# A change to a kernel

A Trainium2 kernel in raw Bass. Each change is traced through the code before it is run; then its result is given, and at the end why.

## The inputs

From the reference program:

~~~python
D_MODEL = 1024
BATCH = 1
SEQ = 256
DEPTH = 1
HGRN_EXPAND = 128
HGRN_WIDTH = D_MODEL
HGRN_HEADS = HGRN_WIDTH // HGRN_EXPAND
HGRN_HEAD_V = HGRN_WIDTH // HGRN_HEADS
HGRN_CHUNK = 16
POOL_WINDOWS = (2, 4, 8, 16)
POOL_GROUPS = len(POOL_WINDOWS)
POOL_WIDTH = D_MODEL
POOL_GROUP_DIM = POOL_WIDTH // POOL_GROUPS
D_FF = 4 * D_MODEL
IN_COLS = 4 * HGRN_WIDTH + POOL_WIDTH + 2 * D_MODEL
DEEPNORM_ALPHA = (2.0 * DEPTH) ** 0.25
DEEPNORM_BETA = (8.0 * DEPTH) ** -0.25
LN_EPS = 1e-5
RMS_EPS = 1e-6
N_MEM = 256
EPS = 1e-6
NEG = -1e30
ROPE_THETA = 10000.0
MOBA_HEADS = 8
MOBA_HD = 64
MOBA_WIDTH = MOBA_HEADS * MOBA_HD
MOBA_BLOCK = 256
MOBA_TOPK = 3
Q_CHUNK = 128
GMLP_GROUPS = 8
GMLP_GD = 64
GMLP_WIDTH = GMLP_GROUPS * GMLP_GD
GMLP_CHUNK = 128
N_BRANCH = 2
IN_COLS_2 = 3 * MOBA_WIDTH + 2 * GMLP_WIDTH + N_BRANCH * D_MODEL
XA_HEADS = 4
XA_HD = 128
XA_WIDTH = XA_HEADS * XA_HD
PEER_HEADS = 8
PEER_NKEYS = 128
PEER_N = PEER_NKEYS * PEER_NKEYS
PEER_DQ = 256
def setup_inputs(seed=0):
    out = dict(first_inputs(seed))
    for name, value in second_inputs(seed + 1).items():
        if name != "x":
            out[name + "_2"] = value
    return out
def setup_inputs(seed=0):
    import zlib
    import numpy as np
    out = dict(_drawn_inputs(seed))
    spreads = {}
    factors = {'lb_logits': 3.216,
     'hgrn_norm_g': 3.805,
     'norm_mix_g_2': 4.353,
     'gmlp_norm_g_2': 6.915,
     'norm_xa_g_2': 8.0,
     'norm_mem_g_2': 8.0,
     'norm_ffn_g_2': 27.84,
     'final_g_2': 31.91}
    for name, (base, spread) in spreads.items():
        noise = np.random.default_rng([zlib.crc32(name.encode()), seed]).standard_normal(out[name].shape)
        drawn = base * np.exp(spread * noise) if base else spread * noise
        out[name] = __import__('jax').numpy.asarray(drawn.astype(out[name].dtype))
    for name, factor in factors.items():
        out[name] = (out[name] * factor).astype(out[name].dtype)
    return out
~~~

## The kernel

This version passes the check below. Parts that the changes do not touch are left out, as marked.

~~~python
from contextlib import ExitStack
import numpy as np
import concourse.bass as bass
import concourse.mybir as mybir
P = 128
T = 256
MT = T // P
D = 1024
DC = D // P
HEADS = 8
CH = 16
NCH = T // CH
# ... lines 13 to 16 left out
XH, XHD = 4, 128
# ... lines 18 to 27 left out
AX = mybir.AxisListType.X
STAGES = [
    ("f", 4, 4), ("q", 4, 4), ("i", 4, 0), ("pv", 4, 4), ("og", 4, 4), ("ga", 4, 4), ("gb", 4, 4),
    ("pool", 1, 4), ("wa", 4, 4), ("wo", 4, 0), ("xka", 1, 1), ("up", 16, 16), ("down", 16, 0),
    ("xv", 2, 2), ("xkb", 1, 1), ("q2", 2, 2), ("k2", 2, 2), ("v2", 2, 2), ("gu", 2, 2), ("gv", 2, 2),
# ... lines 33 to 38 stand in the diff
    BLOCK[_n], RING[_n], GROUPS[_n] = _b, _r, (_nb, _ng)
    _b, _r = _b + _nb, _r + _ng
NBLOCKS = _b
WIDE, WBLOCKS = {}, {}
_w = 0
for _n, _k in [("i", 2), ("wo", 2), ("down", 8), ("wo2", 2), ("xo", 1)]:
    WIDE[_n], WBLOCKS[_n] = _w, _k
    _w += 4
def half_end(b, h=1):
    return 2 * b + h + 1
def group_end(stage, j):
    nb, ng = GROUPS[stage]
    if ng < nb:
        return half_end(BLOCK[stage] + (nb // ng) * (j + 1) - 1)
    per = ng // nb
    return half_end(BLOCK[stage] + j // per, 1 if per == 1 else (j % per) * 2 // per)
# ... lines 55 to 66 left out
VEC = {n: 8 * i for i, n in enumerate(
# ... lines 68 to 80 left out
class Steps:
    def __init__(self, eng, sem):
        self.eng, self.sem, self.n, self.dyn = eng, sem, 0, 0
        self.met = None
    def do(self, ins):
        ins.then_inc(self.sem, 1)
        self.n += 1
    def sync(self):
        self.wait(self.sem, self.dyn + self.n)
    def wait(self, sem, value):
        if self.met and not isinstance(value, int):
            value = self.eng.to_reg(value)
            self.eng.wait_ge(*self.met)
        self.eng.wait_ge(sem, value)
# ... lines 95 to 113 left out
def build(nc, weights, vecs, consts, xT, x, mem, rows, gws, gbs, subkeys, experts, out):
    ctx = ExitStack()
    with ctx:
# ... lines 117 to 126 left out
        def unit(name, u, shape, dt=F32, off=0):
            size = int(np.prod(shape[1:])) * 4
            o = BASE + SMALL + u * UB + off
            assert o + size <= BASE + SMALL + 24 * UB
            return nc.alloc_sbuf_tensor_at(name, shape, dt, offset=o)
        def sem(name):
            return ctx.enter_context(nc.semaphore(name))
# ... lines 134 to 145 left out
        opA, opB = pair("opA", 8, DC), pair("opB", 10, DC)
        both_C = unit("both_C", 12, [P, 2, DC, T], F32R)
        opC = both_C[:, 0, :, :], both_C[:, 1, :, :]
        XF = unit("XF", 14, [P, DC, T])
        Q = unit("Q", 14, [P, HEADS, T])
        FK = unit("FK", 15, [P, HEADS, T])
        KE = unit("KE", 16, [P, HEADS, T])
        G = unit("G", 17, [P, HEADS, T])
        EG = unit("EG", 18, [P, HEADS, T])
        KI = unit("KI", 19, [P, HEADS, T])
        VN = unit("VN", 10, [P, MT, HEADS, P])
        K2 = unit("K2", 15, [P, HEADS, T // QUAD, PAIR])
        K3 = unit("K3", 15, [P, HEADS, MT, QUAD], off=4096)
        KB = unit("KB", 17, [P, HEADS, P], off=4096)
        KN = unit("KN", 17, [P, HEADS, P])
        Q2 = unit("Q2", 18, [P, HEADS, T // QUAD, PAIR])
        Q3 = unit("Q3", 18, [P, HEADS, MT, QUAD], off=4096)
# ... lines 163 to 169 stand in the diff
        GA = unit("GA", 19, [P, DC, T])
        GB = unit("GB", 16, [P, DC, T])
        SQ = unit("SQ", 20, [P, MT, HEADS, P])
        ON = unit("ON", 17, [P, MT, HEADS, P])
        MB = unit("MB", 14, [P, DC, T])
        AM = unit("AM", 18, [P, 4, 2, T])
        MEM = unit("MEM", 21, [P, MT, D])
        XR = unit("XR", 23, [P, MT, D])
        LNR = unit("LNR", 22, [P, 2, D])
# ... lines 179 to 184 left out
        VX = unit("VX", 8, [P, MT, XH * XHD], off=4096)
        XN = unit("XN", 21, [P, MT, D])
# ... lines 187 to 190 left out
        V2 = unit("V2", 17, [P, MT, 512])
        GU = unit("GU", 17, [P, 4, T], off=4096)
        GV = unit("GV", 18, [P, MT, 512])
# ... lines 194 to 270 left out
        psum = ctx.enter_context(nc.psum_tensor("ps", [P, 8, 512], F32))
        def bank(r):
            return psum[:, r % 2, :]
# ... lines 274 to 293 left out
        def wait_query(eng, j, m):
            if m:
                eng.wait_ge(gemm_done, half_end(PQ0 + j))
            else:
                eng.wait_ge(half_done, 5 + j)
# ... lines 299 to 302 left out
        first_in, gemm_done = sem("first_in"), sem("gemm_done")
# ... lines 304 to 312 left out
        dve_step, act_step, pool_step = sem("dve_step"), sem("act_step"), sem("pool_step")
# ... lines 314 to 317 left out
        o_done, sq_done, o_var, o_std = sem("o_done"), sem("sq_done"), sem("o_var"), sem("o_std")
        on_ready, o_ready, pooled_ready, m_ready = (
            sem("on_ready"), sem("o_ready"), sem("pooled_ready"), sem("m_ready"))
# ... lines 321 to 337 left out
        pq_in = {j: sem(f"pq_in{j}") for j in PQW}
        dot_done, gelu_done, coef_ready, dg_ready, up_done = (
            sem("dot_done"), sem("gelu_done"), sem("coef_ready"), sem("dg_ready"), sem("up_done"))
        fin_x, fin_sq, fin_ms, fin_sd, fin_r, fin_y, fin_z, stored = (
# ... lines 342 to 348 stand in the diff
        def wait_drained(eng, stage, j):
            r = RING[stage] + j
            eng.wait_ge(drained[r % 2], r // 2 + 2)
        def wide(eng, stage, n):
            eng.wait_ge(gemm_done, half_end(BLOCK[stage] + WBLOCKS[stage] * (n // 2 + 1) - 1))
            return psum[:, 4 + n, :]
        def wait_wide(eng, stage, n):
            eng.wait_ge(wide_drained, WIDE[stage] + n)
        def wait_stage(eng, stage, n):
            for j in range(max(0, n - 2), n):
                wait_drained(eng, stage, j)
        def has_hi(eng, name, j):
            eng.wait_ge(split_hi, SPLIT[name] + j + 1)
        def has_lo(eng, name, j):
            eng.wait_ge(split_lo, SPLIT[name] + j + 1)
        def two(op, j):
            return op[0][:, 2 * j:2 * j + 2, :], op[1][:, 2 * j:2 * j + 2, :]
        def batch(eng, name, j=0):
            a = AUX[name] + j
            eng.wait_ge(aux_done, a + 1)
            return aux_bank(name, j)
        def drain_aux(ins, name, j=0):
            ins.then_inc(aux_drained[(AUX[name] + j) % 2], 1)
        def wait_aux(eng, name, j=0):
            a = AUX[name] + j
            eng.wait_ge(aux_drained[a % 2], a // 2 + 1)
# ... lines 375 to 387 left out
        def wait_row(eng, it, k):
            if not isinstance(it, int):
                n = LOOPED[0] * TOPK + k
                eng.wait_ge(row_in[UNIT_OF[n]], (it - LOOPED[0]) * 16 + 16 * NTH[n])
                return R[UNIT_OF[n]]
            n = it * TOPK + k
            eng.wait_ge(row_in[UNIT_OF[n]], 16 * NTH[n])
# ... lines 395 to 399 left out
        def _(sp):
            def load_x(h):
                sp.dma_start(XF[:, 4 * h:4 * h + 4, :], xT[:, 4 * h:4 * h + 4, :]).then_inc(x_in[h], 16)
            def load(b, s, after=None):
                if after is not None:
                    sp.wait_ge(gemm_done, after)
# ... lines 406 to 446 left out
        def _(pe):
            def take(s, ready):
                pe.wait_ge(lo_ready, ready)
                return w_hi[s], w_lo[s]
            def free_bank(r):
                pe.wait_ge(drained[r % 2], r // 2 + 1)
            def parts(w, op):
                return ((w[0], op[1]), (w[1], op[0]), (w[0], op[0]))
            def across(dst, w, op, ks, first=True, last=True, k0=0):
                for c in range(2):
                    for i in ks:
                        for n, (a, b) in enumerate(parts(w, op)):
                            mm = pe.matmul(dst[:, c * T:(c + 1) * T], a[:, i, c * P:(c + 1) * P],
# ... lines 460 to 462 left out
                                           skip_group_check=True)
                return mm
            def down(dst, w, op, ks, first=True, last=True, k0=0):
                for m in range(MT):
                    for i in ks:
                        for n, (a, b) in enumerate(parts(w, op)):
                            mm = pe.matmul(dst[:, m * 256:(m + 1) * 256],
# ... lines 470 to 472 left out
                                           skip_group_check=True)
                return mm
            def halves_of(kind, dst, s, op, ready, need=None, first=True, last=True, k0=0, mid=None):
                for h in range(2):
                    if mid and h == 1:
                        mid()
                    w = take(s, ready + h)
                    if need:
                        has_lo(pe, *need[h])
                    kind(dst, w, op, range(4 * h, 4 * h + 4), first and h == 0, last and h == 1, k0
                         ).then_inc(gemm_done, 1)
            def one(stage, j, op, kind, need=None, mid=None):
# ... lines 485 to 490 stand in the diff
                w = raw[b % 4] if j < 2 else PQW[j]
                for h in hs:
                    if h == 0:
                        free_bank(r)
# ... lines 495 to 497 left out
                    for c in range(2):
                        for k in range(4 * h, 4 * h + 4):
                            mm = pe.matmul(bank(r)[:, c * P:(c + 1) * P], w[:, k, c * P:(c + 1) * P],
                                           H4[:, k, m * P:(m + 1) * P], start=(c == 0 and k == 0),
                                           stop=(k == 7), skip_group_check=True)
                    if m:
                        mm.then_inc(gemm_done, 1)
# ... lines 505 to 516 left out
            def wide_groups(stage, op, name=None, mid=None):
                for g in range(2):
                    if mid and g == 1:
                        mid()
                    for k in range(WBLOCKS[stage]):
                        b = BLOCK[stage] + WBLOCKS[stage] * g + k
                        for h in range(2):
# ... lines 524 to 526 left out
                            for m in range(MT):
                                for i in (2 * h, 2 * h + 1):
                                    for n, (a, o) in enumerate(parts(w, op)):
                                        mm = pe.matmul(
# ... lines 531 to 534 left out
                                            skip_group_check=True)
# ... lines 536 to 538 left out
                            mm.then_inc(gemm_done, 1)
            def first_of(name):
                return ((name, 1), (name, 3))
            def halves(stage, j, op, kind, need=None):
                b = BLOCK[stage] + j
                for h in range(2):
# ... lines 545 to 549 left out
                    kind(bank(r), w, op, range(4 * h, 4 * h + 4), k0=-4 * h).then_inc(gemm_done, 1)
# ... lines 551 to 570 left out
            for p in range(4):
# ... lines 572 to 577 left out
                if p % 2:
                    mm.then_inc(gemm_done, 1)
# ... lines 580 to 601 left out
            def cross(n):
                m, q = n // 2, n % 2
                dst = free_aux(*cross_batch(n))
                for h in range(4):
                    hh, t = 4 * q + h, slice(m * P, (m + 1) * P)
                    pe.matmul(dst[:, h * P:(h + 1) * P], KE[:, hh, t], Q[:, hh, t], start=True, stop=True)
                    for k in range(2):
                        pe.matmul(dst[QUAD * k:QUAD * k + PAIR,
                                      h * P + QUAD * k + PAIR:h * P + QUAD * (k + 1)],
                                  K2[:, hh, 2 * m + k, :], Q2[:, hh, 2 * m + k, :], start=True, stop=True,
                                  skip_group_check=True)
# ... lines 613 to 623 left out
            def outputs(m):
# ... lines 625 to 628 left out
                for h in range(HEADS):
                    dst = psum[:, 4 + 2 * m + h // 4, (h % 4) * P:(h % 4 + 1) * P]
                    mm = pe.matmul(dst, PT[:, m, h, :], VN[:, m, h, :], start=(h % 4 == 0), stop=True,
                                   skip_group_check=True)
                if m:
                    for h in range(HEADS):
                        dst = psum[:, 6 + h // 4, (h % 4) * P:(h % 4 + 1) * P]
                        mm = pe.matmul(dst, QB[:, h, :], S[:, h, :], start=False, stop=True,
                                       skip_group_check=True)
                mm.then_inc(o_done, 1)
            def outputs_turn(j):
                if j == 0:
                    pe.wait_ge(on_ready, 1)
                to_across("oT", ON_, j)
            ON_ = ON[:, :, :, :].rearrange("p m h d -> p m (h d)")
            one("pv", 0, opA, across)
            one("pv", 1, opA, across)
            scores(0)
            scores(1)
            one("pv", 2, opA, across)
            scores(2)
            scores(3)
# ... lines 651 to 666 stand in the diff
                one("ga", j, opA, across)
            outputs_turn(0)
            outputs_turn(1)
            one("ga", 3, opA, across)
            outputs_turn(2)
            outputs_turn(3)
            for j in range(4):
                one("gb", j, opA, across)
            def pool_groups(h):
                b = BLOCK["pool"]
                w = take(b % 4, half_end(b, h))
                for g in (2 * h, 2 * h + 1):
                    has_lo(pe, "pooled", g)
                    r = RING["pool"] + g
                    free_bank(r)
                    mm = across(bank(r), w, opB, range(2 * g, 2 * g + 2))
                mm.then_inc(gemm_done, 1)
            pool_groups(0)
            pool_groups(1)
            one("wa", 0, opC, across, first_of("o"))
# ... lines 687 to 705 left out
            def up_block(s, ready, need=None):
                dst = up_banks(s)
                for h in range(2):
                    w_up, w_down = take((b0 + s) % 4, ready + h)
                    if need:
                        has_lo(pe, *need[h])
                    for c in range(2):
                        for k in range(4 * h, 4 * h + 4):
                            pe.matmul(dst[:, c, :], w_up[:, k, c * P:(c + 1) * P], both_C[:, :, k, :],
                                      start=(k == 0), stop=False, skip_group_check=True)
                            mm = pe.matmul(dst[:, c, 0:T], w_down[:, k, c * P:(c + 1) * P], both_C[:, 0, k, :],
                                           start=False, stop=(k == 7), skip_group_check=True)
                    mm.then_inc(gemm_done, 1)
            for s in range(4):
                free_bank(r0 + s)
                up_block(s, half_end(b0 + s, 0), first_of("ln1") if s == 0 else None)
            with pe.Fori(1, 4) as i:
                for s in range(4):
                    pe.wait_ge(drained[(r0 + s) % 2], i * 2 + ((r0 + s) // 2 + 1))
                    up_block(s, i * 8 + half_end(b0 + s, 0))
# ... lines 726 to 732 stand in the diff
                    to_across("h2T", XN, j)
            one("xkb", 0, opB, across, mid=turn_mixed)
            one("q2", 0, opC, across, first_of("h2"))
            one("q2", 1, opC, across)
# ... lines 737 to 743 stand in the diff
                else:
                    pe.wait_ge(quad_read, 2)
                for part in range(2):
                    for h in range(4):
                        rw = slice(32 * h, 32 * h + 32)
                        dst = psum[:, 4 + h, :]
                        mm = pe.matmul(dst[:, 0:P], QR[rw, a, part, 0:P], KR[rw, a, part, 0:P],
                                       start=(part == 0), stop=(part == 1), skip_group_check=True)
                        mm = pe.matmul(dst[:, P:3 * P], QR[rw, a, part, P:T], KR[rw, a, part, :],
                                       start=False, stop=(part == 1), skip_group_check=True)
                mm.then_inc(quad_done, 1)
            def att_turn(a):
                pe.wait_ge(att_p, a + 1)
                for h in range(4):
                    for n in range(3):
                        mm = pe.transpose(psum[:, 4 + h, n * P:(n + 1) * P],
                                          AS[:, h, n * P:(n + 1) * P], ident)
                mm.then_inc(quad_done, 1)
            def att_values(a):
                pe.wait_ge(att_t, a + 1)
                if a == 0:
                    wait_stage(pe, "v2", 2)
                dst = free_aux(f"pv{a}")
                for h in range(4):
# ... lines 768 to 770 left out
                    pe.matmul(o, V2[:, 0, vs], ATT[:, h, 0:T], start=True, stop=False,
                              skip_group_check=True)
                    mm = pe.matmul(o[:, P:T], V2[:, 1, vs], ATT[:, h, T:3 * P], start=False,
                                   stop=True, skip_group_check=True)
                mm.then_inc(aux_done, 1)
            def spatial(n):
                dst = free_aux("z", n)
                for c in range(2):
                    for m in range(MT):
                        for half in range(2):
                            g = 2 * (2 * n + c) + half
                            mm = pe.matmul(dst[64 * half:64 * half + 64,
                                               (c * MT + m) * P:(c * MT + m + 1) * P],
                                           GV[:, m, g * 64:(g + 1) * 64], WS[:, g, :],
                                           start=True, stop=True, skip_group_check=True)
                mm.then_inc(aux_done, 1)
            att_scores(0)
# ... lines 788 to 796 stand in the diff
            att_turn(1)
            one("ga2", 2, opC, across)
            att_values(1)
            one("ga2", 3, opC, across)
            one("gb2", 0, opC, across)
            one("gb2", 1, opC, across)
# ... lines 803 to 806 left out
            one("gb2", 2, opC, across)
            one("gb2", 3, opC, across)
            for j in range(2):
                halves("ma", j, AT, across, "at")
            for j in range(2):
                halves("gm", j, GM, across, "gm")
            def side_half(stage, op, g, m, k, h):
                nk = WBLOCKS[stage]
                b = BLOCK[stage] + nk * g + k
                w = take(b % 4, half_end(b, h))
                for i in (2 * h, 2 * h + 1):
                    for n, (a, o) in enumerate(parts(w, op)):
                        mm = pe.matmul(psum[:, 4 + 2 * m + g, :], o[:, 4 * k + i, m * P:(m + 1) * P],
# ... lines 820 to 822 left out
                                       skip_group_check=True)
                if m:
                    mm.then_inc(gemm_done, 1)
# ... lines 826 to 831 left out
            def both_sides(stage, op, name):
                nk = WBLOCKS[stage]
                for k in range(nk):
                    b = BLOCK[stage] + k
                    for h in range(2):
                        w = take(b % 4, half_end(b, h))
                        has_lo(pe, name, 2 * k + h)
                        for m in range(MT):
                            for i in (2 * h, 2 * h + 1):
                                for n, (a, o) in enumerate(parts(w, op)):
                                    mm = pe.matmul(psum[:, 4 + 2 * m, :], o[:, 4 * k + i, m * P:(m + 1) * P],
# ... lines 843 to 845 left out
                                                   skip_group_check=True)
                        mm.then_inc(gemm_done, 1)
# ... lines 848 to 854 left out
            def cross_query(m, pieces):
                r = RING["xq"] + m
                for k, h in pieces:
# ... lines 858 to 868 left out
                    if m:
                        mm.then_inc(gemm_done, 1)
# ... lines 871 to 890 left out
            def cross_values(m):
                wait_stage(pe, "xv", 2)
# ... lines 893 to 945 left out
            def sums(it, g):
                m = it // 8
                pe.wait_ge(dg_ready, 8 * it + g + 1)
                for k in range(*PICKS[it][g]):
                    rows_ = wait_row(pe, it, k)
                    for n in range(2):
                        mm = pe.matmul(psum[:, 4 + 2 * m + n, :], DIAG[:, k, :],
                                       rows_[:, D + n * 512:D + (n + 1) * 512],
                                       start=(it % 8 == 0 and k == 0), stop=True,
                                       skip_group_check=True)
# ... lines 956 to 994 left out
        def _(act):
            st = Steps(act, act_step)
            def upper(s, in_at, halves_=(0, 1)):
                for h in halves_:
                    act.wait_ge(raw_ready[s], in_at)
                    act.activation(w_hi[s][:, 4 * h:4 * h + 4, :], raw[s][:, 4 * h:4 * h + 4, :],
                                   ACT.Copy).then_inc(hi_ready, 1)
# ... lines 1002 to 1005 left out
            for h in range(2):
                ks = slice(4 * h, 4 * h + 4)
                act.wait_ge(x_in[h], 16)
                act.activation(opA[0][:, ks, :], XF[:, ks, :], ACT.Copy).then_inc(split_hi, 1)
# ... lines 1010 to 1013 left out
            act.activation(w_hi[1][:, 0:4, :], raw[1][:, 0:4, :], ACT.Copy).then_inc(hi_ready, 1)
            upper(1, 16, halves_=(1,))
            split_to = [1]
            def ahead(b):
                while split_to[0] < min(b, BLOCK["pq"] - 1):
                    split_to[0] += 1
                    upper(split_to[0] % 4, 16 * (split_to[0] // 4 + 1))
            def upper_half(b, h):
                split_to[0] = b
                upper(b % 4, 16 * (b // 4 + 1), halves_=(h,))
            def evac(stage, j, dst, func, further=True):
                pb = group(act, stage, j)
# ... lines 1026 to 1031 stand in the diff
                pa = batch(act, name, j)
                if gain is None:
                    return act.activation(two(op, j)[0], v3(pa, 2), ACT.Copy).then_inc(split_hi, 1)
                for c in (2 * j, 2 * j + 1):
                    g = vec[:, VEC[gain] + c:VEC[gain] + c + 1]
                    src = pa[:, (c % 2) * T:(c % 2 + 1) * T]
                    ins = act.activation(op[0][:, c, :], src, ACT.Copy, scale=g)
                    if c % 2 == 0:
                        st.do(ins)
                ins.then_inc(split_hi, 1)
            act.wait_ge(lb_diff, 1)
            act.activation(lbd[:, :], lbd[:, :], ACT.Exp).then_inc(lb_exp, 1)
            ahead(2)
            for j in range(4):
                evac("f", j, FK[:, 2 * j:2 * j + 2, :], ACT.Sigmoid)
            act.wait_ge(f_ready, 1)
            act.activation(KE[:, :, :], FK[:, :, :], ACT.Ln).then_inc(logf_ready, 1)
            for j in range(2):
                evac("q", j, Q[:, 2 * j:2 * j + 2, :], ACT.Silu)
# ... lines 1051 to 1053 left out
            for j in range(2, 4):
                evac("q", j, Q[:, 2 * j:2 * j + 2, :], ACT.Silu)
            act.wait_ge(kd_ready, 1)
            act.activation(KE[:, :, :], KE[:, :, :], ACT.Exp).then_inc(ke_exp, 1)
            ahead(14)
            for j in range(4):
                evac("pv", j, PV[:, 2 * j:2 * j + 2, :], ACT.Copy, further=j < 3)
            for q in range(2):
                drain_aux(act.activation(KN[:, 4 * q:4 * q + 4, :], v3(batch(act, "kT", q), 4), ACT.Copy),
# ... lines 1063 to 1069 stand in the diff
                               psum[:, 4 + 2 * m:6 + 2 * m, :].rearrange("p a b -> p (a b)"), ACT.Square
                               ).then_inc(sq_done, 1)
            act.dma_start(MEM[:, :, :], mem.rearrange("(m p) d -> p m d", p=P)).then_inc(mem_in, 16)
            for j in range(4):
                evac("ga", j, GA[:, 2 * j:2 * j + 2, :], ACT.Sigmoid)
# ... lines 1075 to 1090 stand in the diff
            act.wait_ge(mem_in, 16)
            for m in range(MT):
                st.do(act.activation(SQ[:, m].rearrange("p h t -> p (h t)"),
                                     MEM[:, m, :], ACT.Square, accum_out=msq[:, m:m + 1]))
            ahead(31)
            st.sync()
            act.activation(mrs[:, :], msq[:, :], ACT.Copy).then_inc(mem_sq, 1)
# ... lines 1098 to 1100 left out
            for j in range(4):
                ahead(31 + j)
                act.wait_ge(m_ready, j + 1)
                hi_of(j, AM[:, j], opA)
            for j in range(4):
                hi_turned("memT", j, opB, "memg")
                ahead(35 + min(j, 1))
            ahead(BLOCK["wo"] + 5)
# ... lines 1109 to 1118 left out
            with act.Fori(0, 4) as i:
                for s in range(4):
                    act.wait_ge(gemm_done, i * 8 + half_end(b0 + s))
                    act.activation(US[:, s % 2], up_banks(s)[:, :, 0:T], ACT.Copy).then_inc(up_copied, 1)
# ... lines 1123 to 1133 left out
            ahead(BLOCK["down"] + 4)
            act.wait_ge(x_res, 2)
            act.dma_start(LNR[:, :, :], rows[2:4, :].partition_broadcast(P)).then_inc(rows_in, 16)
            ahead(BLOCK["xkb"])
# ... lines 1138 to 1144 left out
            def scaled(n):
                act.wait_ge(rms_rst, n)
                act.activation(XN[:, 1, :], XR[:, 1, :], ACT.Copy, scale=rst[:, 1:2]).then_inc(rms_z, 1)
            act.wait_ge(gemm_done, half_end(BLOCK["down"] + 15))
            act.dma_start(GR[:, :], rows[4:5, 0:512].rearrange("a n -> (a n)").partition_broadcast(P)
                          ).then_inc(gml_in, 16)
            act.dma_start(WS[:, :, :], gws).then_inc(gml_in, 16)
# ... lines 1152 to 1158 stand in the diff
                if m == 0:
                    st.do(ins)
# ... lines 1161 to 1167 stand in the diff
                if j == 1:
                    ahead(BLOCK["q2"] + 1)
            evac("xkb", 0, KX[:, 2:4, :], ACT.Copy, further=False)
# ... lines 1171 to 1177 stand in the diff
                    for m in range(MT):
                        sl = slice(0, P) if m == 0 else slice(P, 3 * P)
                        ins = act.activation(AS[:, h, sl], AS[:, h, sl], ACT.Exp,
                                             bias=amx[:, 2 * h + m:2 * h + m + 1],
# ... lines 1182 to 1185 left out
            def turned(a, n, src, dst):
                act.wait_ge(quad_done, n)
                act.activation(dst, src, ACT.Copy).then_inc(att_t, 1)
            warm(ACT.Exp)
            exps(0)
            for j in range(2):
# ... lines 1192 to 1198 stand in the diff
            for m in range(MT):
                ins = act.activation(ZB[:, 0].rearrange("p a b c -> p (a b c)"), GV[:, m, :],
                                     ACT.Square, accum_out=ssq[:, m, 1:2])
                if m == 0:
# ... lines 1203 to 1206 left out
            for j in range(2):
                evac("ga2", j, GA2[:, 2 * j:2 * j + 2, :], ACT.Sigmoid)
            turned(1, 4, psum[:, 4:8, 0:384], ATT[:, :, :])
            for j in range(2, 4):
                evac("ga2", j, GA2[:, 2 * j:2 * j + 2, :], ACT.Sigmoid)
            hi_of(1, v3(batch(act, "pv1"), 2), AT)
            for j in range(4):
                evac("gb2", j, GB2[:, 2 * j:2 * j + 2, :], ACT.Sigmoid)
                if j == 1:
                    for n in range(2):
                        act.wait_ge(gm_ready, n + 1)
                        hi_of(n, ZB[:, n].rearrange("p c m t -> p c (m t)"), GM)
            ahead(BLOCK["gm"] + 1)
            for j in range(4):
# ... lines 1221 to 1224 left out
                else:
                    act.wait_ge(gemm_done, half_end(BLOCK["ma"] + 1))
                    act.dma_start(LNR[:, :, :], rows[5:7, :].partition_broadcast(P)).then_inc(rows2_in, 16)
            ahead(BLOCK["wo2"] + 3)
            act.wait_ge(gemm_done, half_end(BLOCK["gm"] + 1))
# ... lines 1230 to 1243 left out
            def hi_side(m, q):
                act.activation(opB[0][:, 4 * q:4 * q + 4, m * P:(m + 1) * P],
                               v3(batch(act, *norm_turn(m, q)), 4), ACT.Copy).then_inc(split_hi, 1)
            def cross_rows(m):
                if m:
                    act.wait_ge(gemm_done, half_end(xq + 1))
# ... lines 1250 to 1252 left out
                drain(act.activation(QN[:, m, :], bank(RING["xq"] + m), ACT.Copy, scale=rst[:, m:m + 1]),
                      "xq", m)
            def cross_across(m):
                name = ("qTa", "qTb")[m]
                drain_aux(act.activation(QX[:, :, m * P:(m + 1) * P], v3(batch(act, name), 4), ACT.Copy), name)
# ... lines 1258 to 1267 left out
            def cross_turned(m, n):
                act.wait_ge(quad_done, 7 + 4 * m + n)
                act.activation(XT[:, 2 * n:2 * n + 2, :, m * P:(m + 1) * P],
                               psum[:, 4 + 2 * m + n, :].rearrange("p (h s t) -> p h s t", h=2, s=2),
                               ACT.Copy).then_inc(xt_second if n else att_t, 1)
            def values_hi(m):
                act.activation(AXo[0][:, :, m * P:(m + 1) * P], v3(batch(act, ("xpva", "xpvb")[m]), 4),
                               ACT.Copy).then_inc(split_hi, 1)
            def rows_across(name, m):
                drain_aux(act.activation(H4[:, 0:4, m * P:(m + 1) * P], v3(batch(act, name, 0), 4),
# ... lines 1278 to 1315 left out
            def head_scores(j, m):
                name = scores_of(j, m)
                act.wait_ge(xn_r, 3 + m)
                drain_aux(act.activation(SC[:, m, 2 * j:2 * j + 2, :], v3(batch(act, *name)[:, 0:T], 2),
# ... lines 1320 to 1343 left out
            def queries(j, m):
                drain(act.activation(QP[:, :, m * P:(m + 1) * P], v3(wait_query(act, j, m), 2), ACT.Copy),
                      "pq", QUERIES.index((j, m)))
            queries(0, 0)
            drain_aux(act.activation(SC[:, 0, 0:2, :], v3(batch(act, *scores_of(0, 0))[:, 0:T], 2), ACT.Copy),
# ... lines 1349 to 1384 left out
            for it in range(1, 15):
                one_, two_ = pass_queries(it)
                late_ = pass_queries(it - 1)[1] if it > 1 else (0, 1)
                for g in range(8):
# ... lines 1389 to 1401 left out
                    if it == 14 and g == 0:
                        act.wait_ge(fin_x, 1)
                        square(0, 0, slice(0, D)).then_inc(fin_sq, 1)
# ... lines 1405 to 1410 left out
            square(1, 1, slice(512, D)).then_inc(fin_sq, 1)
            last_root(1)
            act.wait_ge(fin_r, 2)
            act.activation(YO[:, 1, 512:D], XN[:, 1, 512:D], ACT.Copy, scale=rst[:, 1:2]).then_inc(fin_z, 1)
            act.wait_ge(fin_z, 1)
            act.dma_start(out[P:2 * P, 512:D], YO[:, 1, 512:D]).then_inc(stored, 16)
        @block.vector
        def _(dve):
            st = Steps(dve, dve_step)
            for s in range(2):
                dve.engine_nop().then_inc(drained[s], 1)
# ... lines 1422 to 1429 left out
            def lo_of(j, src, op, name):
                lower(j, src, op, name).then_inc(split_lo, 1)
            def lo_drained(name, batch_, jb):
                wait_aux(dve, batch_, jb)
                dve.engine_nop().then_inc(split_lo, 1)
            def lo_turned(name, batch_, j, op, gain=None):
                pa = batch(dve, batch_, j)
                if gain is None:
                    ins = lower(j, v3(pa, 2), op, name)
                else:
                    has_hi(dve, name, j)
                    for c in (2 * j, 2 * j + 1):
                        ins = dve.scalar_tensor_tensor(
                            out=op[1][:, c, :], in0=pa[:, (c % 2) * T:(c % 2 + 1) * T],
                            scalar=V(gain, c), in1=op[0][:, c, :], op0=ALU.mult, op1=ALU.subtract)
                        if c % 2 == 0:
                            st.do(ins)
                drain_aux(ins, batch_, j)
                lo_drained(name, batch_, j)
# ... lines 1449 to 1475 left out
            V = lambda n, c: vec[:, VEC[n] + c:VEC[n] + c + 1]
# ... lines 1477 to 1550 left out
            def levels_near():
# ... lines 1552 to 1560 left out
                dve.engine_nop().then_inc(levels_ready, 1)
# ... lines 1562 to 1584 left out
            def masked(batch_, m, q, mask):
                pa = batch(dve, *batch_)
# ... lines 1587 to 1590 left out
                drain_aux(ins, *batch_)
# ... lines 1592 to 1624 left out
            for q in range(2):
                drain_aux(dve.tensor_copy(S[:, 4 * q:4 * q + 4, :], v3(batch(dve, "state", q), 4)), "state", q)
# ... lines 1627 to 1629 left out
            for q in range(2):
                masked(("sx23", q), 1, q, xm)
            st.then(dve.tensor_tensor(sumB[:, 4:6, o:], sumA[:, 6:8, o:], sumA[:, 6:8, o - 8:o + T - 8],
                                      ALU.add))
            ahead_low(21)
# ... lines 1635 to 1640 stand in the diff
            st.sync()
            dve.tensor_scalar(st16[:, :], st16[:, :], 1.0 / P, RMS_EPS, ALU.mult, ALU.add
                              ).then_inc(o_var, 1)
            ahead_low(23)
            dve.wait_ge(o_std, 1)
# ... lines 1646 to 1681 stand in the diff
                st.do(dve.scalar_tensor_tensor(out=MB[:, 2 * j, :], in0=pb[:, 0:T], scalar=V("ps", 2 * j),
                                               in1=GB[:, 2 * j, :], op0=ALU.mult, op1=ALU.mult))
                drain(dve.scalar_tensor_tensor(out=MB[:, 2 * j + 1, :], in0=pb[:, T:], scalar=V("ps", 2 * j + 1),
                                               in1=GB[:, 2 * j + 1, :], op0=ALU.mult, op1=ALU.mult),
# ... lines 1686 to 1694 left out
            dve.tensor_scalar(mrs[:, :], mrs[:, :], 1.0 / D, RMS_EPS, ALU.mult, ALU.add
# ... lines 1696 to 1702 left out
            for j in range(4):
                pb = group(dve, "wa", j)
                drain(dve.tensor_tensor(AM[:, j], v3(pb, 2), GA[:, 2 * j:2 * j + 2, :], ALU.mult),
# ... lines 1706 to 1769 left out
            for j in range(4):
                pa = batch(dve, "ln1T", j)
# ... lines 1772 to 1778 left out
                drain_aux(ins, "ln1T", j)
                wait_aux(dve, "ln1T", j)
                dve.engine_nop().then_inc(ln_op, 1)
# ... lines 1782 to 1826 left out
            for stage, dst in (("q2", QR), ("k2", KR)):
                for j in range(2):
                    ahead_low(BLOCK[stage] + j + 2)
                    pb = group(dve, stage, j)
# ... lines 1831 to 1833 left out
                    drain(dve.tensor_tensor(dst[:, j, 1, :], R1[:, 1, :], R2[:, 0, :], ALU.add), stage, j)
# ... lines 1835 to 1856 left out
            dve.engine_nop().then_inc(quad_read, 1)
# ... lines 1858 to 1861 left out
            dve.engine_nop().then_inc(quad_read, 1)
# ... lines 1863 to 1867 left out
            def att_out(a):
                pa = batch(dve, f"pv{a}")
                drain_aux(lower(a, v3(pa, 2), AT, "at"), f"pv{a}")
# ... lines 1871 to 1884 left out
            for n in range(2):
                ahead_low(BLOCK["gb2"] + 3 + n)
                pa = batch(dve, "z", n)
                bs = BS[:, 2 * n:2 * n + 2, :]
                for m in range(MT):
                    ins = dve.tensor_tensor(
# ... lines 1891 to 1894 left out
                drain_aux(ins, "z", n)
# ... lines 1896 to 1901 left out
            for j in range(4):
                if j % 2 == 0:
                    ahead_low(BLOCK["gm"] + j // 2)
                pb = group(dve, "ma", j)
                drain(dve.tensor_tensor(MA[:, 2 * j:2 * j + 2, :], v3(pb, 2),
                                        GA2[:, 2 * j:2 * j + 2, :], ALU.mult), "ma", j)
            wait_stage(dve, "ma", 4)
            for j in range(4):
                pb = group(dve, "gm", j)
                drain(dve.tensor_tensor(AM[:, j], v3(pb, 2), GB2[:, 2 * j:2 * j + 2, :], ALU.mult),
# ... lines 1912 to 1921 left out
            def residual_side(stage, n, m, g):
                if stage == "wo2" and g == 0:
                    dve.wait_ge(gemm_done, half_end(BLOCK["wo2"] + 1))
                elif m:
                    dve.wait_ge(gemm_done, half_end(BLOCK["wo2"] + 3 if stage == "wo2" else BLOCK["xo"] + g))
# ... lines 1927 to 1929 left out
                dve.tensor_tensor(xs, xs, psum[:, 4 + 2 * m + g, :], ALU.add).then_inc(wide_drained, 1)
# ... lines 1931 to 1941 left out
            def lo_side(m, q):
                pa = batch(dve, *norm_turn(m, q))
                has_hi(dve, *norm_parts(m, q))
                sl = (slice(None), slice(4 * q, 4 * q + 4), slice(m * P, (m + 1) * P))
                drain_aux(dve.tensor_tensor(opB[1][sl], v3(pa, 4), opB[0][sl], ALU.subtract), *norm_turn(m, q))
# ... lines 1947 to 1965 left out
            def values_lo(m):
                name = ("xpva", "xpvb")[m]
                pa = batch(dve, name)
                has_hi(dve, *values_parts(m))
                ts = slice(m * P, (m + 1) * P)
                drain_aux(dve.tensor_tensor(AXo[1][:, :, ts], v3(pa, 4), AXo[0][:, :, ts], ALU.subtract), name)
                lo_drained("ax", name, 0)
            def rows_across(name, m):
                drain_aux(dve.tensor_copy(H4[:, 4:8, m * P:(m + 1) * P], v3(batch(dve, name, 1), 4)), name, 1)
# ... lines 1975 to 2322 left out
        def _(pool):
# ... lines 2324 to 2326 left out
            def free_slot(n):
# ... lines 2328 to 2331 left out
                elif OPENED[n][1] is not None:
                    pool.wait_ge(gemm_done, OPENED[n][1])
# ... lines 2334 to 2345 left out
def kernel(**inputs):
# ... lines 2347 to 2349 left out
    def k1024(w):
        c = w.shape[1] // 256
        return w.reshape(8, P, c, 256).transpose(2, 1, 0, 3).reshape(c, P, 2048)
    def k512(w):
        return w.reshape(4, P, 2, 2, 256).transpose(2, 1, 3, 0, 4).reshape(2, P, 2048)
    def wide(w):
        k, n = w.shape[0] // 512, w.shape[1] // 512
        return w.reshape(k, 4, P, n, 512).transpose(3, 0, 2, 1, 4).reshape(n * k, P, 2048)
    w_in = a["w_in"][0]
    c = lambda n: slice(n * 1024, (n + 1) * 1024)
    q_, f_, i_, og_, pv_, ga_, gb_ = (w_in[:, c(n)] for n in range(7))
# ... lines 2361 to 2374 stand in the diff
    ]
    weights = np.concatenate(pieces)
    assert weights.shape[0] == NBLOCKS
    col = lambda v: v.reshape(8, P).T
# ... lines 2379 to 2418 left out
~~~

## The check

Each version is built for the chip and then run in the instruction-level simulator with its race detector on. The run must end, and the outputs must be finite and agree with the reference within bounds. A version can fail by a data race, a semaphore race, a deadlock, NaN or inf, wrong values, a read of memory that it has not written, or a refusal by the build. The simulator fills memory that was never written with NaN and refuses most reads of bytes that still belong to an earlier tile.

## Change 1, to the kernel above

~~~diff
--- before.py
+++ after.py
@@ -33,6 +33,7 @@
     ("ga2", 4, 4), ("gb2", 4, 4), ("ma", 2, 4), ("gm", 2, 4), ("wo2", 4, 0), ("xq", 2, 2),
     ("xo", 2, 0), ("pq", 8, 16),
 ]
+BY_ROWS = ("og", "xv", "v2", "gv")
 BLOCK, RING, GROUPS = {}, {}, {}
 _b = _r = 0
 for _n, _nb, _ng in STAGES:
@@ -163,7 +164,7 @@
         QB = unit("QB", 21, [P, HEADS, P])
         PT = unit("PT", 20, [P, MT, HEADS, P])
         S = unit("S", 21, [P, HEADS, P], off=4096)
-        OG = unit("OG", 22, [P, HEADS, T])
+        OG = unit("OG", 22, [P, MT, D])
         PV = unit("PV", 23, [P, DC, T])
         sumA = unit("sumA", 12, [P, DC, T + 16])
         sumB = unit("sumB", 12, [P, 6, T + 16], off=8 * (T + 16) * 4)
@@ -342,7 +343,10 @@
             sem("fin_x"), sem("fin_sq"), sem("fin_ms"), sem("fin_sd"), sem("fin_r"), sem("fin_y"),
             sem("fin_z"), sem("stored"))
         def group(eng, stage, j):
-            eng.wait_ge(gemm_done, group_end(stage, j))
+            if stage in BY_ROWS:
+                eng.wait_ge(gemm_done, half_end(BLOCK[stage] + j // 2 * 2 + 1, j % 2))
+            else:
+                eng.wait_ge(gemm_done, group_end(stage, j))
             return bank(RING[stage] + j)
         def drain(ins, stage, j):
             ins.then_inc(drained[(RING[stage] + j) % 2], 1)
@@ -485,6 +489,22 @@
                 r, b = RING[stage] + j, BLOCK[stage] + j
                 free_bank(r)
                 halves_of(kind, bank(r), b % 4, op, half_end(b, 0), need, mid=mid)
+            def by_rows(stage, g, k, op):
+                b = BLOCK[stage] + 2 * g + k
+                for m in range(MT):
+                    r = RING[stage] + 2 * g + m
+                    if k == 0:
+                        free_bank(r)
+                    for h in range(2):
+                        w = take(b % 4, half_end(b, h))
+                        for i in (2 * h, 2 * h + 1):
+                            for n, (a, o) in enumerate(parts(w, op)):
+                                mm = pe.matmul(bank(r), o[:, 4 * k + i, m * P:(m + 1) * P],
+                                               a[:, 2 * i:2 * i + 2, :].rearrange("p a b -> p (a b)"),
+                                               start=(k == 0 and i == 0 and n == 0),
+                                               stop=(k == 1 and i == 3 and n == 2), skip_group_check=True)
+                        if m:
+                            mm.then_inc(gemm_done, 1)
             def query(j, m, hs=(0, 1)):
                 i, b = QUERIES.index((j, m)), PQ0 + j
                 r = RING["pq"] + i
@@ -651,16 +671,16 @@
             one("pv", 3, opA, across)
             keys_turn(0)
             keys_turn(1)
-            one("og", 0, opA, across)
+            by_rows("og", 0, 0, opA)
             cross(0)
             cross(1)
-            one("og", 1, opA, across)
+            by_rows("og", 0, 1, opA)
             state(0)
             state(1)
-            one("og", 2, opA, across)
+            by_rows("og", 1, 0, opA)
             cross(2)
             cross(3)
-            one("og", 3, opA, across)
+            by_rows("og", 1, 1, opA)
             outputs(0)
             outputs(1)
             for j in range(3):
@@ -726,7 +746,7 @@
             wait_drained(pe, "up", 14)
             wide_groups("down", HT, "h")
             for j in range(2):
-                one("xv", j, opB, down)
+                by_rows("xv", 0, j, opB)
             def turn_mixed():
                 pe.wait_ge(rms_z, 2)
                 for j in range(4):
@@ -737,7 +757,7 @@
             for j in range(2):
                 one("k2", j, opC, across)
             for j in range(2):
-                one("v2", j, opC, down)
+                by_rows("v2", 0, j, opC)
             def att_scores(a):
                 if a == 0:
                     wait_stage(pe, "k2", 2)
@@ -788,9 +808,9 @@
             for j in range(2):
                 one("gu", j, opC, across)
             att_turn(0)
-            one("gv", 0, opC, down)
+            by_rows("gv", 0, 0, opC)
             att_scores(1)
-            one("gv", 1, opC, down)
+            by_rows("gv", 0, 1, opC)
             att_values(0)
             one("ga2", 0, opC, across)
             one("ga2", 1, opC, across)
@@ -1026,6 +1046,11 @@
                 drain(act.activation(dst, v3(pb, 2), func), stage, j)
                 if further:
                     ahead(BLOCK[stage] + j + 3)
+            def evac_rows(stage, j, dst, func, further=True):
+                pb = group(act, stage, j)
+                drain(act.activation(dst, pb, func), stage, j)
+                if further:
+                    ahead(BLOCK[stage] + j + 3)
             def hi_of(j, src, op):
                 act.activation(two(op, j)[0], src, ACT.Copy).then_inc(split_hi, 1)
             def hi_turned(name, j, op, gain=None):
@@ -1063,7 +1088,7 @@
                           "kT", q)
             ahead(BLOCK["pv"] + 6)
             for j in range(4):
-                evac("og", j, OG[:, 2 * j:2 * j + 2, :], ACT.Sigmoid)
+                evac_rows("og", j, OG[:, j % 2, 512 * (j // 2):512 * (j // 2) + 512], ACT.Sigmoid)
             for m in range(MT):
                 act.wait_ge(o_done, m + 1)
                 act.activation(SQ[:, m].rearrange("p h t -> p (h t)"),
@@ -1075,16 +1100,15 @@
                 if j == 0:
                     act.wait_ge(o_var, 1)
                     act.activation(st16[:, :], st16[:, :], ACT.Sqrt).then_inc(o_std, 1)
-                if j == 2:
+                if j == 1:
                     for g in range(4):
                         act.wait_ge(pooled_ready, g + 1)
                         hi_of(g, PV[:, 2 * g:2 * g + 2, :], opB)
+                if j >= 2:
+                    hi_turned("oT", 2 * j - 4, opC, "hg")
+                    hi_turned("oT", 2 * j - 3, opC, "hg")
             for j in range(4):
                 evac("gb", j, GB[:, 2 * j:2 * j + 2, :], ACT.Sigmoid)
-                if j == 0:
-                    for g in range(4):
-                        act.wait_ge(o_ready, g + 1)
-                        hi_of(g, OG[:, 2 * g:2 * g + 2, :], opC)
                 if j == 2:
                     has_lo(act, "pooled", 3)
                     act.dma_start(XR[:, :, :], x.rearrange("(m p) d -> p m d", p=P)).then_inc(xr_in, 16)
@@ -1152,7 +1176,7 @@
             act.dma_start(BS[0:64, :, :], gbs[0].partition_broadcast(64)).then_inc(gml_in, 16)
             act.dma_start(BS[64:128, :, :], gbs[1].partition_broadcast(64)).then_inc(gml_in, 16)
             ahead(BLOCK["xkb"])
-            evac("xv", 0, VX[:, :, 0:256], ACT.Copy, further=False)
+            evac_rows("xv", 0, VX[:, 0, :], ACT.Copy, further=False)
             for m in range(MT):
                 act.wait_ge(x_new, m + 1)
                 ins = act.activation(XN[:, m, :], XR[:, m, :], ACT.Square, accum_out=ssq[:, m, 0:1])
@@ -1161,7 +1185,7 @@
             ins.then_inc(rms_sq, 1)
             root(1)
             scaled(1)
-            evac("xv", 1, VX[:, :, 256:512], ACT.Copy, further=False)
+            evac_rows("xv", 1, VX[:, 1, :], ACT.Copy, further=False)
             ahead(BLOCK["q2"])
             for j in range(4):
                 hi_turned("h2T", j, opC, "mixg")
@@ -1171,7 +1195,7 @@
             ahead(BLOCK["q2"] + 2)
             ahead(BLOCK["v2"] + 1)
             for j in range(2):
-                evac("v2", j, V2[:, :, 256 * j:256 * j + 256], ACT.Copy)
+                evac_rows("v2", j, V2[:, j, :], ACT.Copy)
             def exps(a):
                 act.wait_ge(att_max, a + 1)
                 for h in range(4):
@@ -1192,7 +1216,7 @@
                 evac("gu", j, GU[:, 2 * j:2 * j + 2, :], ACT.Gelu_apprx_tanh)
             turned(0, 2, psum[:, 4:8, 0:384], ATT[:, :, :])
             for j in range(2):
-                evac("gv", j, GV[:, :, 256 * j:256 * j + 256], ACT.Gelu_apprx_tanh)
+                evac_rows("gv", j, GV[:, j, :], ACT.Gelu_apprx_tanh)
             exps(1)
             hi_turned("pv0", 0, AT)
             wait_stage(act, "gv", 2)
@@ -1635,6 +1659,11 @@
             for g in range(4):
                 pooled(g)
             ahead_low(22)
+            wait_stage(dve, "og", 4)
+            for m in range(MT):
+                dve.wait_ge(o_done, m + 1)
+                st.do(dve.tensor_tensor(OG[:, m, :], psum[:, 4 + 2 * m:6 + 2 * m, :].rearrange("p a d -> p (a d)"),
+                                        OG[:, m, :], ALU.mult))
             for m in range(MT):
                 dve.wait_ge(sq_done, m + 1)
                 st.do(dve.tensor_reduce(st16[:, HEADS * m:HEADS * m + HEADS], SQ[:, m], AX, ALU.add))
@@ -1646,36 +1675,21 @@
             st.then(dve.reciprocal(st16[:, :], st16[:, :]))
             for m in range(MT):
                 ins = dve.tensor_tensor(
-                    ON[:, m], psum[:, 4 + 2 * m:6 + 2 * m, :].rearrange("p a (h d) -> p (a h) d", d=P),
+                    ON[:, m], OG[:, m, :].rearrange("p (h d) -> p h d", d=P),
                     st16[:, HEADS * m:HEADS * m + HEADS].rearrange("p (h d) -> p h d", d=1)
                     .broadcast_to([P, HEADS, P]), ALU.mult)
                 if m == 0:
                     st.do(ins)
             ins.then_inc(on_ready, 1)
             ahead_low(24)
-            def normed(j):
-                pa = batch(dve, "oT", j)
-                if j == 0:
-                    wait_stage(dve, "og", 4)
-                for h in (2 * j, 2 * j + 1):
-                    ins = dve.scalar_tensor_tensor(
-                        out=OG[:, h, :], in0=pa[:, (h % 2) * T:(h % 2 + 1) * T], scalar=V("hg", h),
-                        in1=OG[:, h, :], op0=ALU.mult, op1=ALU.mult)
-                    if h % 2 == 0:
-                        st.do(ins)
-                drain_aux(ins, "oT", j)
-                wait_aux(dve, "oT", j)
-                dve.engine_nop().then_inc(o_ready, 1)
-            normed(0)
-            normed(1)
             for g in range(4):
                 lo_of(g, PV[:, 2 * g:2 * g + 2, :], opB, "pooled")
             ahead_low(25)
-            normed(2)
-            normed(3)
+            lo_turned("o", "oT", 0, opC, "hg")
+            lo_turned("o", "oT", 1, opC, "hg")
             ahead_low(26)
-            for j in range(4):
-                lo_of(j, OG[:, 2 * j:2 * j + 2, :], opC, "o")
+            lo_turned("o", "oT", 2, opC, "hg")
+            lo_turned("o", "oT", 3, opC, "hg")
             ahead_low(29)
             def pool_out(j):
                 pb = group(dve, "pool", j)
@@ -2361,14 +2375,14 @@
     w2 = a["w_in_2"][0]
     order = np.arange(512).reshape(2, 4, 2, 32).transpose(0, 2, 1, 3).reshape(-1)
     pieces = [
-        k1024(f_), k1024(q_), wide(i_), k1024(pv_), k1024(og_), k1024(ga_), k1024(gb_),
+        k1024(f_), k1024(q_), wide(i_), k1024(pv_), wide(og_), k1024(ga_), k1024(gb_),
         a["w_pool"][0].reshape(4, 2, P, 256).transpose(2, 0, 1, 3).reshape(1, P, 2048),
         k1024(a["w_a"][0]), wide(a["w_out"][0]), k1024(a["xa_w_kv_2"][0][:, :256]),
         k1024(a["w_up"][0]),
         wide(a["w_down"][0]),
-        k1024(a["xa_w_kv_2"][0][:, 512:]), k1024(a["xa_w_kv_2"][0][:, 256:512]),
-        k1024(w2[:, 0:512][:, order]), k1024(w2[:, 512:1024][:, order]), k1024(w2[:, 1024:1536]),
-        k1024(w2[:, 1536:2048]), k1024(w2[:, 2048:2560]), k1024(w2[:, 2560:3584]),
+        wide(a["xa_w_kv_2"][0][:, 512:]), k1024(a["xa_w_kv_2"][0][:, 256:512]),
+        k1024(w2[:, 0:512][:, order]), k1024(w2[:, 512:1024][:, order]), wide(w2[:, 1024:1536]),
+        k1024(w2[:, 1536:2048]), wide(w2[:, 2048:2560]), k1024(w2[:, 2560:3584]),
         k1024(w2[:, 3584:4608]), k512(a["moba_w_proj_2"][0]), k512(a["gmlp_w_proj_2"][0]),
         wide(a["w_out_2"][0]), wide(a["xa_w_q_2"][0]), wide(a["xa_w_o_2"][0]),
         k1024(a["peer_w_q_2"][0]),
~~~

### Trace

1. Hunks in order.
- `BY_ROWS` names og, xv, v2, gv.
- OG becomes `[P, MT, D]` in unit 22.
- `group` gets new gemm_done values for those stages.
- `by_rows` writes ring banks 0/1 and increments gemm_done.
- PE calls change for og, xv, v2, gv.
- `evac_rows` is added on ACT, and og, xv, v2, gv use it.
- ACT moves the pooled hi split to ga j=1, and replaces the OG split by `hi_turned("oT", ..., opC, "hg")` at ga j=2,3.
- DVE gains two multiplies reading PSUM banks 4..7 into OG. ON now reads OG. `normed` becomes `lo_turned`.
- Weight packing becomes `wide` for the four stages.

2. Size of OG: 2*1024*4 = 8192 bytes, the same as 8*256*4. It stays in its unit.

3. Do weights match `by_rows`? `wide` gives block n*2+k with layout [P, 4, 512]. `b = BLOCK[stage] + 2*g + k` picks n=g. `a[:, 2*i:2*i+2, :]` is chunk i, 512 columns. The other operand is `o[:, 4*k+i, m*P:(m+1)*P]`, so contraction row 4k+i pairs correctly. Half h uses i=2h,2h+1, hence w slices 4h..4h+3, the half that `take(..., half_end(b,h))` awaits. The output is 128 tokens by 512 columns, one full bank. `start` is set only at k=0, i=0, n=0, and nothing else opens a group in that bank. Values are right.

4. Do gemm_done counts agree? Each block increments once per h, at m=1: two per block, as before. With og at block 16:
- j=0 waits half_end(17,0)=35. That increment comes from k=1, m=1, h=0, after all of m=0.
- j=1 waits half_end(17,1)=36, the last matmul of m=1.
- j=2 waits 39, j=3 waits 40.
MATMULs complete in program order by the Trainium skill's TensorE page, so each wait covers its bank. At an increment both m passes have read that half of the weights, so a reload gated on it is safe.

5. Ring banks. og has RING 12. At g=0, `free_bank(12)` wants drained[0] >= 7, met by the initial nop plus rings 0,2,..,10. `free_bank(13)` wants drained[1] >= 7, met by pv 3. g=1 wants 8 and 8, after og j=0 and j=1. ACT drains those from counts 35 and 36, both before block 18. No cycle.

6. Can weight splitting stall? Before og j=0 ACT has split through block 18, so block 17 is available. og j=0 leads to `ahead(19)`, j=1 to 20, j=2 to 21, j=3 to 22. Block 19 is split before count 39 is needed. DVE's `ahead_low(21)` and `ahead_low(22)` follow these. Some DVE calls between the masks are left out; the printed ones close no cycle. For gv, `att_scores(1)` stands between the two blocks and waits `quad_read` 2, whose surrounding DVE lines are left out; ACT has `turned(0, ...)` before gv j=0, and gu j=1 already splits through gv+2. No printed line makes a cycle.

7. xv and v2. `VX[:, 0, :]` is [P,512], as is the bank, with token row m=j. `V2[:, j, :]` is likewise. xv j=1 is drained after `scaled(1)`; xkb needs only xv j=0's bank. `wait_stage(..., 2)` still covers both drains. These hold.

8. oT schedule. At ga j=2 ACT waits for oT 0 and 1. PE issues those turns after ga 2 and `on_ready`. DVE reaches `on_ready` through `ahead_low(23)`, fed by ga j=0, and `o_std`, also at j=0. Then `ahead_low(24)` is fed by ga j=1, the pooled lows by the hi splits at j=1, and `ahead_low(25)` by ga j=2 before `hi_turned`. lo_turned 0 and 1 drain the aux banks; PE does ga 3 and turns 2, 3. `ahead_low(26)` is fed by ga j=3. DVE then frees turns 2 and 3. The pass through gb similarly gets 27, 28, 29 in order. Both split counters keep pooled before o, and `wa` waits ("o",1),("o",3). No deadlock.

9. Does opC overwrite live sums? opC sits in units 12 and 13 with sumA and sumB. ACT waits `pooled_ready` 4 at ga j=1 before writing opC at j=2. The body of `pooled` is left out, but that wait stands before every opC write. opB overlaps VN in unit 10; ACT has already waited `o_done` 2, so the readers are finished.

10. The moved PSUM read. DVE now runs
`wait_stage(dve, "og", 4)`, then `dve.wait_ge(o_done, m + 1)`, then a `tensor_tensor` reading `psum[:, 4 + 2 * m:6 + 2 * m, :]`. ACT runs `act.wait_ge(o_done, m + 1)`, then `act.activation(SQ[:, m]..., psum[:, 4+2*m:6+2*m, :], ACT.Square)`. For m=0 both read banks 4 and 5 on all 128 partitions from o_done=1; for m=1 banks 6 and 7 from o_done=2. Is one held behind the other? `wait_stage` wants drained 9 and 9, which ACT's og evacuations supply just before its Square, not after. DVE waits `sq_done` only in the following loop. ACT waits nothing from the new multiply. So no semaphore orders the two reads.

11. Is that harmless, both being reads? The Trainium skill's PSUM page says no: ScalarE-read with VectorE-read on one bank and quadrant raises `PSUM_COLLISION` and returns wrong data. In the old code DVE read these banks only after `sq_done` and `o_std`, so the ordering was complete. The window is real: ACT's Square of 1024 elements runs near 1 µs, and DVE's multiply becomes eligible at the same semaphore value.

12. The multiply's other hazards. OG in place is elementwise. PSUM is one input only, OG the other, which is legal. `st.sync` after the reduces covers the multiplies before ON reads OG. PE's later use of banks 4..7 sits behind `on_ready`. The column order h*128+d matches OG's 512*g layout, and the rms is taken of the ungated o. Values would be right.

13. Weighing. Counts, layouts and the oT handoff hold. The remaining fault is the unordered pair of reads, ACT Square against DVE multiply, on banks 4..7. It would be met at the first head output, as a PSUM bank conflict. Doubt remains about whether the detector counts reads against reads. The forecast is a bank conflict.

Verdict before the run: it fails with a data race (chance of passing: 42 in 100).

### Result

The version failed with a data race.

~~~text
PsumBankConflict: PSUM bank conflict (core 0): DVE READ(ps) and the earlier Activation READ(ps) both use PSUM bank 4, partitions 0-31, and nothing orders them: the earlier instruction is Activation instruction #74 and engine DVE is only synchronized with Activation instructions through #73.
Prior Instruction I-5954 : ACT Activation wait:S[o_done]>=1 out=[dt.float32@SQ_91_set:[[2048, 128], [1, 1024]]] in=[dt.float32@ps_set+2048:[[4096, 128], [1, 1024]], 0, 1, 0] func=ActivationFunctionType.Square  update:S[sq_done]++1
Current Instruction I-7777 : DVE TensorTensor wait:S[o_done]>=1 out=[dt.float32@OG_85_set:[[2048, 128], [1, 1024]]] in=[dt.float32@ps_set+2048:[[4096, 128], [1, 1024]], dt.float32@OG_85_set:[[2048, 128], [1, 1024]]] op=AluOpType.mult  update:S[dve_step]++1
~~~

## Trying a fix

Steps 10 and 11 found this: the DVE multiply I-7777 waits only `o_done` 1, as does ACT's Square I-5954, on bank 4. The multiply has to wait `sq_done`, which Square raises on completion and which already implies `o_done`. The `hi_turned` and `lo_turned` pairs are ordered by `has_hi`.

~~~diff
--- before.py
+++ after.py
@@ -1662,5 +1662,5 @@
             wait_stage(dve, "og", 4)
             for m in range(MT):
-                dve.wait_ge(o_done, m + 1)
+                dve.wait_ge(sq_done, m + 1)
                 st.do(dve.tensor_tensor(OG[:, m, :], psum[:, 4 + 2 * m:6 + 2 * m, :].rearrange("p a d -> p (a d)"),
                                         OG[:, m, :], ALU.mult))
~~~

Each multiply now follows the Square on its own two banks, and through that Square's `o_done` wait also the matmuls. Square 1 reads banks 6 and 7 while multiply 0 reads 4 and 5. ACT waits for nothing of the multiply before raising `sq_done` 2, so no cycle arises. What remains is a fault hidden behind this one, in the earlier opC writes or in left-out lines around gv; none shows in the printed code. Chance of passing: 85 in 100.

The patched version passed the check.

The run confirms the order in the simulator; the patched version was not run on a chip. The patch cures the fault and gives up only the overlap of a Square with the multiply on the same banks. The other order, each Square behind its multiply through a new semaphore, would serve too. "waits only `o_done` 1" leaves out `wait_stage(dve, "og", 4)`, which the multiply also stands behind.

## Why change 1 failed

The rule comes from the Trainium skill's PSUM page: accesses by two engines to one bank and quadrant have to be ordered, reads against reads included, although no value passes between them. The pair on banks 6 and 7 had the same gap.

Before the change DVE read these banks for `ON` only behind both `sq_done` waits and `o_std`. On a chip, overlapping reads would raise that page's status 1004 and mostly return wrong data.

The trace in hindsight. The forecast was right. Steps 10 and 11 decided it and hold. Recounted: og gemm_done 35, 36, 39 and 40; drained 7 and 7, then 8 and 8, then 9 and 9 for `wait_stage`; splits through 18, then 19 to 22.

The doubt in step 13 about reads against reads is settled by the message. Steps 6 and 9 rested partly on left-out DVE lines and the body of `pooled`; the patched version keeps those parts and passed, which supports them in the simulator only. No second fault showed.

To carry over. When a change moves or adds an engine's access to PSUM, read or write, find what orders it against each access by another engine to the same bank and quadrant; a shared wait on the producer does not order two readers.
